# A change to a kernel

A Trainium2 kernel in Tile. Each change is traced through the code before it is run; then its result is given, and at the end why.

## The inputs

From the reference program:

~~~python
D_MODEL = 2048
BATCH = 1
SEQ = 256
DEPTH = 1
N_HEADS = 16
N_KV_GROUPS = 2
HEADS_PER_GROUP = N_HEADS // N_KV_GROUPS
HEAD_DIM = 128
CMP_BLOCK = 32
CMP_STRIDE = 16
CMP_HIDDEN = 2 * HEAD_DIM
SEL_BLOCK = 64
SEL_TOP_N = 16
WINDOW = 512
Q_BLOCK = SEL_BLOCK
FORCE_BONUS = 1e6
CONV_CH = D_MODEL
CONV_WIDTH = 31
FFN_HIDDEN = 256 * ((8 * D_MODEL // 3 + 255) // 256)
FFN_CONV_WIDTH = 3
ADA_SCALE = 0.5
EPS = 1e-6
NEG_INF = -1e30
Q_WIDTH = N_HEADS * HEAD_DIM
KV_WIDTH = N_KV_GROUPS * HEAD_DIM
IN_PROJ_WIDTHS = (Q_WIDTH,) + (KV_WIDTH,) * 6 + (3 * N_HEADS, 2 * CONV_CH, 2 * D_MODEL)
IN_PROJ_WIDTH = sum(IN_PROJ_WIDTHS)
kernel_name = 'nsa_conformer_convffn_hybrid_block'
_drawn_inputs = setup_inputs
def setup_inputs(seed: int = 0) -> dict:
    key = jax.random.key(seed)
    ks = jax.random.split(key, 25)
    L, D = DEPTH, D_MODEL
    def nrm(k, shape, s):
        return jax.random.normal(k, shape, jnp.float32) * s
    return {
        'x': nrm(ks[0], (BATCH, SEQ, D), 1.0),
        'c': nrm(ks[1], (BATCH, D), 1.0),
        'w_ada': nrm(ks[2], (L, D, 6 * D), ADA_SCALE * D ** -0.5),
        'b_ada': nrm(ks[3], (L, 6 * D), 0.01),
        'norm1_g': 1.0 + nrm(ks[4], (L, D), 0.02),
        'w_in': nrm(ks[5], (L, D, IN_PROJ_WIDTH), D ** -0.5),
        'cmp_pe': nrm(ks[6], (L, CMP_BLOCK, HEAD_DIM), 0.1),
        'w_kc1': nrm(ks[7], (L, CMP_BLOCK * HEAD_DIM, CMP_HIDDEN), (CMP_BLOCK * HEAD_DIM) ** -0.5),
        'w_kc2': nrm(ks[8], (L, CMP_HIDDEN, HEAD_DIM), CMP_HIDDEN ** -0.5),
        'w_vc1': nrm(ks[9], (L, CMP_BLOCK * HEAD_DIM, CMP_HIDDEN), (CMP_BLOCK * HEAD_DIM) ** -0.5),
        'w_vc2': nrm(ks[10], (L, CMP_HIDDEN, HEAD_DIM), CMP_HIDDEN ** -0.5),
        'w_o_nsa': nrm(ks[11], (L, Q_WIDTH, D), Q_WIDTH ** -0.5),
        'conv_dw_w': nrm(ks[12], (L, CONV_WIDTH, CONV_CH), CONV_WIDTH ** -0.5),
        'conv_dw_b': nrm(ks[13], (L, CONV_CH), 0.01),
        'conv_ln_g': 1.0 + nrm(ks[14], (L, CONV_CH), 0.02),
        'conv_ln_b': nrm(ks[15], (L, CONV_CH), 0.01),
        'conv_pw_w': nrm(ks[16], (L, CONV_CH, D), CONV_CH ** -0.5),
        'conv_pw_b': nrm(ks[17], (L, D), 0.01),
        'w_out': nrm(ks[18], (L, D, D), D ** -0.5),
        'norm2_g': 1.0 + nrm(ks[19], (L, D), 0.02),
        'ffn_w_up': nrm(ks[20], (L, D, 2 * FFN_HIDDEN), D ** -0.5),
        'ffn_dw_w': nrm(ks[21], (L, FFN_CONV_WIDTH, 2 * FFN_HIDDEN), FFN_CONV_WIDTH ** -0.5),
        'ffn_dw_b': nrm(ks[22], (L, 2 * FFN_HIDDEN), 0.01),
        'ffn_w_down': nrm(ks[23], (L, FFN_HIDDEN, D), FFN_HIDDEN ** -0.5),
        'final_g': 1.0 + nrm(ks[24], (D,), 0.02),
    }
def setup_inputs(seed=0):
    import zlib
    import numpy as np
    out = dict(_drawn_inputs(seed))
    spreads = {}
    factors = {'b_ada': 5.678,
     'norm1_g': 8.0,
     'cmp_pe': 8.0,
     'w_kc1': 6.454,
     'w_kc2': 6.391,
     'conv_dw_b': 36.139,
     'conv_ln_g': 31.516,
     'conv_ln_b': 61.718,
     'conv_pw_b': 45.699,
     'norm2_g': 8.0,
     'ffn_dw_b': 34.149,
     'final_g': 8.158}
    for name, (base, spread) in spreads.items():
        noise = np.random.default_rng([zlib.crc32(name.encode()), seed]).standard_normal(out[name].shape)
        drawn = base * np.exp(spread * noise) if base else spread * noise
        out[name] = jnp.asarray(drawn.astype(out[name].dtype))
    for name, factor in factors.items():
        out[name] = (out[name] * factor).astype(out[name].dtype)
    return out
~~~

## The kernel

This version passes the check below. Parts that the changes do not touch are left out, as marked.

~~~python
from collections import deque
from contextlib import ExitStack
import concourse.bass as bass
import concourse.tile as tile
from concourse import mybir
from concourse.masks import make_identity
from concourse._compat import with_exitstack
F32 = mybir.dt.float32
F32R = mybir.dt.float32r
AF = mybir.ActivationFunctionType
ALU = mybir.AluOpType
AX = mybir.AxisListType
PSUM = bass.MemoryType.PSUM
P = 128
D = 2048
T = 256
NT = T // P
KB = D // P
# ... lines 19 to 25 left out
CW = 31
# ... lines 27 to 35 left out
C_KW = 3072
C_VW = 3328
C_GA = 3632
C_GG = 5680
C_MA = 7728
C_MB = 9776
NGATE = 48
WT = 1024
LN_SILU = 1500
# ... lines 45 to 52 stand in the diff
SB = 8
PACE = 5000
@with_exitstack
def block_kernel(ctx, tc, x, c, w_ada, b_ada, norm1_g, w_in, cmp_pe, w_kc1, w_kc2, w_vc1, w_vc2,
                 w_o_nsa, conv_dw_w, conv_dw_b, conv_ln_g, conv_ln_b, conv_pw_w, conv_pw_b,
                 w_out, norm2_g, ffn_w_up, ffn_dw_w, ffn_dw_b, ffn_w_down, final_g, out):
    nc = tc.nc
    x, out = x[0], out[0]
    w_ada, w_in, w_kc1, w_kc2, w_vc1, w_vc2 = (a[0] for a in (w_ada, w_in, w_kc1, w_kc2, w_vc1, w_vc2))
    w_o_nsa, conv_pw_w, w_out, ffn_w_up, ffn_w_down = (
        a[0] for a in (w_o_nsa, conv_pw_w, w_out, ffn_w_up, ffn_w_down))
    const = ctx.enter_context(tc.tile_pool(name="const", bufs=1))
    wp = ctx.enter_context(tc.tile_pool(name="wp", bufs=3))
    acts = ctx.enter_context(tc.tile_pool(name="acts", bufs=2))
    big = ctx.enter_context(tc.tile_pool(name="big", bufs=3))
    tmp = ctx.enter_context(tc.tile_pool(name="tmp", bufs=4))
    small = ctx.enter_context(tc.tile_pool(name="small", bufs=SB))
    ps_acc = ctx.enter_context(tc.tile_pool(name="ps_acc", bufs=2, space=PSUM))
    ps_t = ctx.enter_context(tc.tile_pool(name="ps_t", bufs=4, space=PSUM))
    n_ = [0]
    def nm(s):
        n_[0] += 1
        return f"{s}_{n_[0]}"
    def t4(shape, dt=F32):
        return tmp.tile(shape, dt, tag="t4", name=nm("t4"))
    def pt(shape):
        return ps_t.tile(shape, F32, tag="pt", name=nm("pt"))
    def sgt(shape):
        return mid.tile(shape, F32, tag="sg", name=nm("sg"), bufs=3)
    def actt():
        return acts.tile([P, KB, 2, T], F32R, tag="act", name=nm("act"))
    def bigt(shape):
# ... lines 85 to 113 stand in the diff
            use(**cost)
            f()
    ident = const.tile([P, P], F32, name="ident")
    make_identity(nc, ident)
    ones = const.tile([P, P], F32, name="ones")
    nc.gpsimd.memset(ones, 1.0)
    def columns(dst, rows, parts):
        v = t4([rows, P])
        r0 = 0
        for a in parts:
            n = a.shape[0]
            nc.sync.dma_start(v[r0:r0 + n, :], a)
            r0 += n
        p_ = pt([P, rows])
        nc.tensor.transpose(p_, v, ident[:rows, :rows])
        nc.vector.tensor_copy(dst, p_)
# ... lines 130 to 132 left out
    cvec = const.tile([P, KB], F32, name="cvec")
    columns(cvec, KB, [blocks_of(c[0])])
    xt = bigt([P, NT, D])
    for t in range(NT):
        nc.sync.dma_start(xt[:, t, :], x[t * P:(t + 1) * P, :])
    cs = const.tile([P, KB], F32, name="cs")
    nc.scalar.activation(cs, cvec, AF.Silu)
    fold = const.tile([P, 32], F32, name="fold")
    nc.vector.tensor_add(fold, ident[:, 0:32], ident[:, 32:64])
    nc.vector.tensor_add(fold, fold, ident[:, 64:96])
    nc.vector.tensor_add(fold, fold, ident[:, 96:128])
    par = const.tile([P, 10, KB], F32, name="par")
    n1g, n2g, cvb, lng, lnb = par[:, 0, :], par[:, 3, :], par[:, 4, :], par[:, 5, :], par[:, 6, :]
    bcol, pwb = (par[:, 1:3, :], par[:, 7:9, :]), par[:, 9, :]
    cw = const.tile([P, CW, KB], F32, name="cw")
    fw = const.tile([P, 4, 2 * FB], F32, name="fw")
    pe = const.tile([P, CMP_BLOCK], F32, name="pe")
    def par_first():
        columns(par[:, 0:3, :].rearrange("p a b -> p (a b)"), 3 * KB, [blocks_of(norm1_g[0]), ball[0], ball[1]])
    def par_rest():
        columns(par[:, 3:, :].rearrange("p a b -> p (a b)"), 7 * KB,
# ... lines 154 to 161 left out
    pars = deque([par_rest] + [lambda i=i: par_conv(i) for i in range(4)] + [lambda i=i: par_ffn(i) for i in range(4)])
    def wtile(src, k0, nk, c0, w):
        raw = wp.tile([P, WT], F32, tag="raw", name=nm("raw"), bufs=4)
        hi = wp.tile([P, WT], F32R, tag="hi", name=nm("hi"))
        lo = wp.tile([P, WT], F32R, tag="lo", name=nm("lo"))
        n = nk * w
        nc.sync.dma_start(raw[:, :n].rearrange("p (k c) -> p k c", c=w),
                          src[k0 * P:(k0 + nk) * P, c0:c0 + w].rearrange("(k p) c -> p k c", p=P))
# ... lines 170 to 185 stand in the diff
        for k, hi, lo in tiles(src, nk, c0, w):
            for t in range(NT):
                o = acc[:, t, :w]
                s = slice(t * P, (t + 1) * P)
                nc.tensor.matmul(o, act[:, k, 0, s], hi, start=k == 0, stop=False)
# ... lines 191 to 208 stand in the diff
            for b in range(2):
                s = slice(b * P, (b + 1) * P)
                nc.tensor.matmul(acc[:, b], hi[:, s], act[:, k], start=k == 0, stop=False, skip_group_check=True)
                nc.tensor.matmul(acc[:, b, 0, :], lo[:, s], act[:, k, 0, :], start=False, stop=k == KB - 1,
                                 skip_group_check=True)
        return acc
    def ada_steps(c0, done, pace):
        box = {}
        def step(k):
            def f():
                raw = wp.tile([P, WT], F32, tag="araw", name=nm("araw"), bufs=2)
                nc.sync.dma_start(raw, w_ada[k * P:(k + 1) * P, c0:c0 + WT])
                if k == 0:
                    acc = box["acc"] = t4([P, WT])
                    nc.vector.tensor_scalar(acc, raw, cs[:, k:k + 1], None, op0=ALU.mult)
                else:
                    acc = box["acc"]
                    nc.vector.scalar_tensor_tensor(acc, raw, cs[:, k:k + 1], acc, op0=ALU.mult, op1=ALU.add)
                if k == KB - 1:
                    done(acc)
            return f
        return [({"dve": 1130, "dma": pace}, step(k)) for k in range(KB)]
    shsc = const.tile([P, 4, KB], F32, name="shsc")
    def to_cols(slot, half):
        def f(acc):
            p_ = pt([P, KB // 2])
            for j in range(KB // 2):
                nc.tensor.matmul(p_[:, j:j + 1], acc[:, j * P:(j + 1) * P], ones[:, 0:1], start=True, stop=True)
            s = slice(half * 8, (half + 1) * 8)
            nc.vector.tensor_add(shsc[:, slot, s], p_, bcol[slot // 2][:, slot % 2, s])
        return f
    def to_bcast(dst, c0, half):
        def f(acc):
            d = dst[:, half * WT:(half + 1) * WT]
            b = b_ada[0:1, c0 + half * WT:c0 + (half + 1) * WT]
            nc.scalar.dma_start(d, bass.AP(tensor=b.tensor, offset=b.offset, ap=[[0, P], [1, WT]]))
            for j in range(2):
                p_ = pt([P, 512])
                nc.tensor.matmul(p_, ones, acc[:, j * 512:(j + 1) * 512], start=True, stop=True)
                nc.vector.tensor_add(d[:, j * 512:(j + 1) * 512], p_, d[:, j * 512:(j + 1) * 512])
        return f
    def rsqrt_cols(ssq, cols, scale):
        v = st(cols)
        nc.vector.tensor_scalar(v, ssq, scale, EPS, op0=ALU.mult, op1=ALU.add)
        s = st(cols)
        nc.scalar.activation(s, v, AF.Sqrt)
        r = st(cols)
        nc.vector.reciprocal(r, s)
        u = st(cols)
        nc.vector.tensor_mul(u, r, r)
        nc.vector.tensor_mul(u, u, v)
        nc.vector.tensor_scalar(u, u, -0.5, 1.5, op0=ALU.mult, op1=ALU.add)
        o = st(cols)
        nc.vector.tensor_mul(o, r, u)
        return o
    def split(dst, src):
        hi, lo = (dst[:, :, 0, :], dst[:, :, 1, :]) if len(dst.shape) == 4 else (dst[:, 0, :], dst[:, 1, :])
        nc.scalar.copy(hi, src)
        nc.vector.tensor_tensor(lo, src, hi, op=ALU.subtract)
    def mod_pair(dst, k, src, a_col, b_col):
        h = t4([P, 2, T])
        for j in range(2):
            nc.scalar.activation(h[:, j, :], src[:, j, :], AF.Identity, bias=b_col[:, k + j:k + j + 1],
# ... lines 272 to 363 stand in the diff
    def conv_blocks(b0, n):
        box = {}
        blk = range(b0, b0 + n)
        def first(b):
            def f():
                if b == b0:
                    box["a"] = cvp.tile([P, n, T], F32, tag="cacc", name=nm("cacc"))
                nc.scalar.activation(box["a"][:, b - b0, :], u[:, b, :], AF.Identity, bias=cvb[:, b:b + 1],
                                     scale=cw[:, CW - 1, b:b + 1])
            return f
        def tap(b, s):
            def f():
                acc = box["a"][:, b - b0, s:]
                nc.vector.scalar_tensor_tensor(acc, u[:, b, :T - s], cw[:, CW - 1 - s, b:b + 1], acc,
                                               op0=ALU.mult, op1=ALU.add)
            return f
        def product(b, s):
            def f():
                if b == b0:
                    box["p"] = cvp.tile([P, n, T], F32, tag="cprod", name=nm("cprod"))
                    if s == 1:
                        nc.gpsimd.memset(box["p"][:, :, 0:1], 0.0)
                nc.scalar.mul(box["p"][:, b - b0, s:], u[:, b, :T - s], cw[:, CW - 1 - s, b:b + 1])
            return f
        def wide(s):
            def f():
                acc, prod = box["a"], box["p"]
                if s == 1:
                    nc.vector.tensor_add(u[:, b0:b0 + n, :], acc, prod)
                else:
                    nc.vector.tensor_add(acc[:, :, s:], acc[:, :, s:], prod[:, :, s:])
            return f
        conv_q.extend(({"act": 600}, first(b)) for b in blk)
        narrow = deque(({"dve": 470}, tap(b, s)) for s in range(2, CW) if s not in WIDE for b in blk)
        each = -(-len(narrow) // len(WIDE))
        for s in WIDE:
            conv_q.extend(({"act": 500}, product(b, s)) for b in blk)
# ... lines 401 to 417 stand in the diff
    kvt = bigt([P, 4, WT])
    kT = kvt[:, 0, :].rearrange("p (g b t) -> p g b t", g=G, b=2)
    vv = kvt[:, 1, :].rearrange("p (b k d) -> p b k d", b=2, k=NT)
    vx = kvt[:, 2, :].rearrange("p (g j d) -> p g j d", g=G, j=4)
    pcT = kvt[:, 3, :].rearrange("p (j t) -> p j t", j=4)
    gates = const.tile([P, NT, 3, H], F32, name="gates")
    kcT = const.tile([P, G, NCMP], F32, name="kcT")
    nc.gpsimd.memset(vx, 0.0)
    def compress(which, w1, w2):
        box = {}
        def blocks(g):
            def f():
                if g == 0:
                    box["f"] = t4([P, CMP_BLOCK, G, NCMP + 1])
                    nc.gpsimd.memset(box["f"][:, :, :, NCMP:], 0.0)
                kv = kcv[:, which * 2 + g, :].rearrange("p (b s) -> p b s", s=CMP_STRIDE)
                for j in range(2):
                    nc.vector.tensor_tensor(
                        box["f"][:, j * CMP_STRIDE:(j + 1) * CMP_STRIDE, g, :NCMP].rearrange("p s b -> p b s"),
                        kv[:, j:j + NCMP, :],
                        pe[:, None, j * CMP_STRIDE:(j + 1) * CMP_STRIDE].to_broadcast([P, NCMP, CMP_STRIDE]), op=ALU.add)
            return f
        def hidden(k0):
            def f():
                if k0 == 0:
                    box["hp"] = pt([P, CMP_HIDDEN])
                raw = wp.tile([P, WT], F32, tag="araw", name=nm("araw"), bufs=2)
                rv = raw.rearrange("p (k c) -> p k c", c=CMP_HIDDEN)
                nc.sync.dma_start(rv, w1[k0 * P:(k0 + 4) * P, :].rearrange("(k p) c -> p k c", p=P))
                for k in range(4):
                    nc.tensor.matmul(box["hp"][32 * k:32 * k + 32, :], box["f"][:, k0 + k].rearrange("p g b -> p (g b)"),
                                     rv[:, k, :], start=k0 == 0, stop=k0 == CMP_BLOCK - 4, skip_group_check=True)
# ... lines 450 to 455 left out
        def flip():
            hq = pt([P, 2, G, NCMP + 1])
            for a in range(2):
                nc.tensor.matmul(hq[:, a].rearrange("p g b -> p (g b)"), box["hs"][:, a * P:(a + 1) * P], fold,
                                 start=True, stop=True)
            if which == 0:
                ht = t4([P, 2, G, NCMP])
                nc.scalar.activation(ht, hq[:, :, :, :NCMP], AF.Silu)
            else:
                ht = t4([P, 2, G, 4, 32])
# ... lines 466 to 469 left out
            box["ht"] = ht
        def project():
            ht, w2t = box["ht"], box["w2"]
            if which == 0:
                o = pt([P, G, NCMP])
# ... lines 475 to 479 left out
            for g in range(G):
                o = pt([P, P])
                for a in range(2):
                    nc.tensor.matmul(o, ht[:, a, g].rearrange("p a b -> p (a b)"), w2t[:, a, :],
                                     start=a == 0, stop=a == 1)
                for j in range(4):
                    nc.vector.tensor_copy(vx[j * 32:(j + 1) * 32, g, j, :], o[j * 32:(j + 1) * 32, :])
        return ([({"dve": 1000}, blocks(g)) for g in range(G)]
# ... lines 488 to 493 stand in the diff
    nc.scalar.copy(kT[:, :, 1, :], kp)
    vp = prod_x(h1, w_in, C_VS, 256)
    nc.scalar.copy(vv[:, 0], vp)
    vp = prod_x(h1, w_in, C_VW, 256 + NGATE)
    nc.scalar.copy(vv[:, 1], vp[:, :, :256])
    nc.scalar.activation(gates.rearrange("p t b h -> p t (b h)"), vp[:, :, 256:], AF.Sigmoid)
    qT = bigt([P, H, T])
    def q_chunk(i):
        qp = prod_w(h1, w_in, C_Q + i * 512, 512)
# ... lines 503 to 505 left out
    drain(heads_q)
# ... lines 507 to 522 left out
    def compressed(g):
        h0 = g * HG
        n = NT * HG
        box = {}
        def scores_c(t):
            def f():
                if t == 0:
                    box["p"] = pt([P, NT, HG, 16])
                for h in range(HG):
                    nc.tensor.matmul(box["p"][:, t, h, :NCMP], qT[:, h0 + h, t * P:(t + 1) * P], kcT[:, g, :],
                                     start=True, stop=True)
# ... lines 534 to 560 left out
        def turn_c():
            p_ = pt([P, 2, T])
# ... lines 563 to 571 left out
    def scores(h):
# ... lines 573 to 582 left out
        for t in range(NT):
# ... lines 584 to 589 left out
            for b in range(2):
                nc.scalar.activation(s[:, b, :n], s[:, b, :n], AF.Exp, bias=nm_[:, 2 * t + b:2 * t + b + 1],
                                     accum_out=sm_[:, 2 * t + b:2 * t + b + 1])
# ... lines 593 to 596 left out
        nc.vector.tensor_tensor(rc.rearrange("p (t b) -> p t b", b=2), rc.rearrange("p (t b) -> p t b", b=2),
                                gates[:, :, 1:3, h], op=ALU.mult)
        held[h] = pr, rc
    def values(h):
        g = h // HG
        pr, rc = held.pop(h)
# ... lines 603 to 606 left out
        op = pt([P, T])
        nc.tensor.matmul(op, vx[:, g, h % 4, :], pcT[:, h // 4, :], start=True, stop=False)
        for b in range(2):
            tp = pt([P, 3, P])
            nc.tensor.transpose(tp[:, 0, :], pr[0][:, b, :P], ident)
            nc.tensor.transpose(tp[:, 1, :], pr[1][:, b, :P], ident)
            nc.tensor.transpose(tp[:, 2, :], pr[1][:, b, P:], ident)
            ts_ = t4([P, 3 * P])
            nc.scalar.copy(ts_, tp.rearrange("p a b -> p (a b)"))
# ... lines 616 to 622 left out
            if h + AHEAD < h0 + n:
                out.append((a, lambda h=h: scores(h + AHEAD)))
            out.append((b, lambda h=h: values(h)))
        return out
    def gate_a(n):
        gp = prod_w(h1, w_in, C_MA + n * 512, 512)
        sg = sgt([P, 4, T])
        nc.scalar.copy(sg, gp)
# ... lines 631 to 639 stand in the diff
    def conv_done():
        cv.__exit__(None, None, None)
        late = ctx.enter_context(tc.tile_pool(name="late", bufs=1))
        gate1["b"] = late.tile([P, D], F32, name="gb", tag="gb")
        for i in range(2):
            ada_q.extendleft(reversed(ada_steps(2 * D + i * WT, to_bcast(gate1["b"], 2 * D, i), 1500)))
    conv_q.append(({}, conv_done))
    lb = {}
    def half_sum(dst, a):
        nc.vector.tensor_add(a[:, 0:2, :], a[:, 0:2, :], a[:, 2:4, :])
        nc.vector.tensor_add(dst, a[:, 0, :], a[:, 1, :])
    def ln_mean1():
        lb["a"] = t4([P, 4, T])
        nc.vector.tensor_add(lb["a"], u[:, 0:4, :], u[:, 4:8, :])
    def ln_mean2():
# ... lines 655 to 657 left out
    def ln_mean4():
        half_sum(lb["a"][:, 0, :], lb["a"])
        mp = pt([P, T])
        nc.tensor.matmul(mp, ones, lb["a"][:, 0, :], start=True, stop=True)
        lb["m"] = mp
        lb["q"] = t4([P, 4, T])
    def ln_centre(j):
        def f():
            v = u[:, 4 * j:4 * j + 4, :]
            nc.vector.scalar_tensor_tensor(v, lb["m"][:, None, :].to_broadcast([P, 4, T]), -1.0 / D, v,
                                           op0=ALU.mult, op1=ALU.add)
            s4 = t4([P, 4, T])
            nc.scalar.activation(s4, v, AF.Square)
            half_sum(lb["q"][:, j, :], s4)
        return f
    def ln_var():
        q = lb["q"]
        half_sum(q[:, 0, :], q)
        vp = pt([P, T])
        nc.tensor.matmul(vp, ones, q[:, 0, :], start=True, stop=True)
        ve = t4([P, 4, T])
# ... lines 679 to 683 left out
        nc.vector.tensor_scalar(ve[:, 3, :], ve[:, 3, :], -0.5, 1.5, op0=ALU.mult, op1=ALU.add)
        nc.vector.tensor_mul(ve[:, 3, :], ve[:, 3, :], ve[:, 2, :])
        lb["r"] = ve[:, 3, :]
    def ln_scale(j):
        def f():
            v = u[:, 4 * j:4 * j + 4, :]
            nc.vector.tensor_tensor(v, v, lb["r"][:, None, :].to_broadcast([P, 4, T]), op=ALU.mult)
        return f
    def ln_silu(b0):
        def f():
            for b in range(b0, b0 + 2):
                nc.scalar.activation(u[:, b, :], u[:, b, :], AF.Silu, bias=lnb[:, b:b + 1], scale=lng[:, b:b + 1])
        return f
    def ln_split(j):
        def f():
            if j == 0:
                lb["uT"] = actt()
            s = slice(4 * j, 4 * j + 4)
            split(lb["uT"][:, s], u[:, s, :])
        return f
    conv_q.extend(({"dve": d, "act": a}, f) for d, a, f in
                  [(1130, 0, ln_mean1), (1130, 0, ln_mean2), (1130, 0, ln_mean3), (900, 0, ln_mean4)]
                  + [(2000, 1050, ln_centre(j)) for j in range(4)] + [(3000, 1700, ln_var)]
                  + [(1130, 0, ln_scale(0))]
                  + [i for j in range(4) for i in [(1130, 0, ln_scale(j + 1))] * (j < 3)
                     + [(0, LN_SILU, ln_silu(4 * j)), (0, LN_SILU, ln_silu(4 * j + 2))]])
    merged = bigt([P, KB, T])
    for n in range(4):
        sg = sga[n] if n < 3 else gate_a(n)
        nc.scalar.activation(sg, sg, AF.Sigmoid)
        yp = prod_w(oT, w_o_nsa, n * 512, 512)
        nc.vector.tensor_mul(merged[:, 4 * n:4 * n + 4, :], yp, sg)
        use(dve=1130, act=1050)
    conv_q.extend(({"dve": LN_SPLIT, "act": LN_SPLIT}, ln_split(j)) for j in range(4))
    hurry = [(dict(cost, dma=1500), f) for cost, f in ada_q]
    ada_q.clear()
    ada_q.extend(hurry)
    gbs = bigt([P, KB, T])
    for n in range(4):
        gp = prod_w(h1, w_in, C_MB + n * 512, 512)
        nc.scalar.activation(gbs[:, 4 * n:4 * n + 4, :], gp, AF.Sigmoid)
        use(act=1050)
    drain(conv_q)
    uT, g1b = lb["uT"], gate1["b"]
    mT = actt()
    for n in range(4):
        yp = prod_w(uT, conv_pw_w, n * 512, 512)
        for j in range(0, 4, 2):
            b = 4 * n + j
            s = slice(b, b + 2)
            for i in range(2):
                nc.vector.scalar_tensor_tensor(gbs[:, b + i, :], yp[:, j + i, :], pwb[:, b + i:b + i + 1], gbs[:, b + i, :],
                                               op0=ALU.add, op1=ALU.mult)
            nc.vector.tensor_add(merged[:, s, :], merged[:, s, :], gbs[:, s, :])
            split(mT[:, s], merged[:, s, :])
        use(dve=3600, act=1100)
    while len(ada_q) > KB:
        ada_q.popleft()[1]()
    x2 = bigt([P, NT, D])
    for t in range(NT):
        nc.scalar.dma_start(x2[:, t, :], x[t * P:(t + 1) * P, :])
    CHUNKS = ((0, 512), (512, 512), (1024, 512), (1536, 256), (1792, 256))
    NC_ = len(CHUNKS)
    def residual(pp, c0, w, ss, i):
        s = slice(c0, c0 + w)
        y = t4([P, NT, w])
        scr = t4([P, NT, w])
        for t in range(NT):
            nc.vector.tensor_tensor(y[:, t, :], pp[:, t, :], g1b[:, s], op=ALU.mult)
            nc.vector.tensor_add(x2[:, t, s], x2[:, t, s], y[:, t, :])
            nc.scalar.activation(scr[:, t, :], x2[:, t, s], AF.Square, accum_out=ss[:, t * NC_ + i:t * NC_ + i + 1])
        if i == 0:
            warm = st(1)
            nc.scalar.activation(warm, ss[:, 0:1], AF.Sqrt)
        use(dve=4.8 * w, act=2.6 * w)
    ss2 = st(NT * NC_)
    for i, (c0, w) in enumerate(CHUNKS):
        residual(prod_x(mT, w_out, c0, w), c0, w, ss2, i)
    drain(ada_q)
    nc.vector.scalar_tensor_tensor(ag[:, 1, :], shsc[:, 3, :], 1.0, n2g, op0=ALU.add, op1=ALU.mult)
    s2 = st(NT)
    nc.vector.reduce_sum(s2, ss2.rearrange("p (t n) -> p t n", n=NC_), axis=AX.X)
    r = rsqrt_cols(s2, NT, 1.0 / D)
    xh = bigt([P, NT, D])
    h2 = actt()
    for k in range(0, KB, 2):
        p_ = pt([P, 2, T])
        c2 = slice(k * P, (k + 2) * P)
        for t in range(NT):
            nc.vector.tensor_scalar(xh[:, t, c2], x2[:, t, c2], r[:, t:t + 1], None, op0=ALU.mult)
# ... lines 774 to 777 left out
    load.update(pe=0.0, dve=0.0, act=0.0, dma=0.0)
# ... lines 779 to 793 left out
        use(act=1600, dve=2200)
    aT = actt()
    def gate_sum(n):
        def f():
            s = slice(n * 512, (n + 1) * 512)
            nc.vector.tensor_mul(ysum[:, :, s], ysum[:, :, s], g1b[:, None, s].to_broadcast([P, NT, 512]))
            nc.vector.tensor_add(x2[:, :, s], x2[:, :, s], ysum[:, :, s])
        return ({"dve": 2260}, f)
    for part, (b0, nb) in enumerate(((0, 16), (16, 16), (32, 12))):
# ... lines 803 to 815 left out
        if part == 2:
            drain(ada_q)
            ss = st(NT * NC_)
        for i, (c0, w) in enumerate(CHUNKS):
# ... lines 820 to 829 left out
    s2 = st(NT)
# ... lines 831 to 835 left out
        for c0, c1, eng in ((0, 640, nc.vector), (640, 1280, nc.scalar), (1280, s.start, nc.vector)):
# ... lines 837 to 857 left out
    for i, (shape, dtype) in enumerate(_OUTS):
# ... lines 859 to 865 left out
~~~

## The check

Each version is built for the chip and then run in the instruction-level simulator with its race detector on. The run must end, and the outputs must be finite and agree with the reference within bounds. A version can fail by a data race, a semaphore race, a deadlock, NaN or inf, wrong values, a read of memory that it has not written, or a refusal by the build. The simulator fills memory that was never written with NaN and refuses most reads of bytes that still belong to an earlier tile. Tile gives a tile its slot at its first write; tiles of one tag take their slots in the order in which the code first writes them, while other ready work may be reordered; a deadlock over slots is found when the kernel is built. The race detector takes semaphore waits and drains, with what follows from them, as order. Queue order serves between TensorE's matmuls and transposes, except in the row-tile case below; on another engine it does not order a compute instruction's write after an earlier compute instruction's read, whatever the distance. It also counts as data races, when nothing orders them, two engines on one PSUM bank and 32-partition quadrant, reads included; two matmuls from different row tiles of one tiling mode into one bank and quadrant; and two Pool instructions in which different Q7 cores both read or both write the same 16 partitions, the cores being counted from each operand's start partition. A wait on an engine's compute instruction covers its earlier compute instructions. Most reads of SBUF or PSUM bytes last written under another tensor's name are refused, padding included.

## Change 1, to the kernel above

~~~diff
--- before.py
+++ after.py
@@ -45,8 +45,6 @@
 LN_SPLIT = 2500
 LAG = 2
 CP = 1500
-DF = 1.0
-WEND = 25
 TL = 1
 HP = 300
 AHEAD = 1
@@ -85,29 +83,37 @@
         return big.tile(shape, F32, tag="big", name=nm("big"))
     def st(cols, rows=P):
         return small.tile([rows, cols], F32, tag="st", name=nm("st"), padded_shape=[P, 16])
-    queues = [deque(), deque(), deque()]
-    heads_q, conv_q, ada_q = queues
+    heads_q, conv_q, ada_q = deque(), deque(), deque()
     load = {"pe": 0.0, "dve": 0.0, "act": 0.0, "dma": 0.0}
     los = deque(maxlen=LAG)
+    share = [0.0, 0.0]
+    def deal(n):
+        share[:] = len(heads_q) / n, 0.0
     def use(**t):
         for k, v in t.items():
             load[k] += v
     def tick():
+        share[1] += share[0]
+        while heads_q and share[1] >= 1.0:
+            share[1] -= 1.0
+            give(heads_q)
         for e in ("dve", "act", "dma"):
-            load[e] = max(load[e], load["pe"] / DF - 8000.0)
+            load[e] = max(load[e], load["pe"] - 8000.0)
         go = True
         while go:
             go = False
-            for q in queues:
-                if q and all(load[e] * DF <= load["pe"] for e in q[0][0]):
-                    cost, f = q.popleft()
-                    use(**cost)
-                    with ExitStack() as es:
-                        es.enter_context(tc.issue_after(los[0]))
-                        if q is heads_q and HP:
-                            es.enter_context(tc.high_priority(HP))
-                        f()
+            for q in (conv_q, ada_q):
+                if q and all(load[e] <= load["pe"] for e in q[0][0]):
+                    give(q)
                     go = True
+    def give(q):
+        cost, f = q.popleft()
+        use(**cost)
+        with ExitStack() as es:
+            es.enter_context(tc.issue_after(los[0]))
+            if q is heads_q:
+                es.enter_context(tc.high_priority(HP))
+            f()
     def drain(q):
         while q:
             cost, f = q.popleft()
@@ -170,16 +176,16 @@
         with tc.high_priority():
             nc.scalar.copy(hi[:, :n], raw[:, :n])
             los.append(nc.vector.tensor_tensor(lo[:, :n], raw[:, :n], hi[:, :n], op=ALU.subtract).ins)
-        use(dma=1.43 * n, act=190 + n / 1.2, dve=60 + n / 0.96)
+        use(dma=1.43 * n, act=190 + n / 1.2, dve=150 + n / 0.96)
         return (hi[:, :n].rearrange("p (k c) -> p k c", c=w), lo[:, :n].rearrange("p (k c) -> p k c", c=w))
-    def tiles(src, nk, c0, w):
+    def tiles(src, nk, c0, w, first=0):
         step = WT // w
-        for k0 in range(0, nk, step):
-            m = min(step, nk - k0)
+        for k0 in range(first, first + nk, step):
+            m = min(step, first + nk - k0)
             hi, lo = wtile(src, k0, m, c0, w)
             for k in range(m):
                 yield k0 + k, hi[:, k, :], lo[:, k, :]
-            use(pe=m * w * 2.53)
+            use(pe=m * w * 2.75)
             tick()
     def prod_x(act, src, c0, w, nk=KB):
         acc = ps_acc.tile([P, NT, 512], F32, tag="acc", name=nm("accx"))
@@ -191,18 +197,22 @@
                 nc.tensor.matmul(o, act[:, k, 0, s], lo, start=False, stop=False)
                 nc.tensor.matmul(o, act[:, k, 1, s], hi, start=False, stop=k == nk - 1)
         return acc[:, :, :w]
-    def prod_w(act, src, c0, w, nk=KB):
-        nb = w // P
-        acc = ps_acc.tile([P, 4, T], F32, tag="acc", name=nm("accw"))
-        for k, hi, lo in tiles(src, nk, c0, w):
+    def sum_w(acc, act, src, c0, first, nk, begin, end):
+        nb = acc.shape[1]
+        for k, hi, lo in tiles(src, nk, c0, nb * P, first):
             for b in range(nb):
                 s = slice(b * P, (b + 1) * P)
-                last = k == nk - 1 and (b % 2 == 1 or b == nb - 1)
-                nc.tensor.matmul(acc[:, b, :], hi[:, s], act[:, k, 0, :], start=k == 0 and b % 2 == 0, stop=False,
-                                 skip_group_check=True)
+                last = end and k == first + nk - 1 and (b % 2 == 1 or b == nb - 1)
+                nc.tensor.matmul(acc[:, b, :], hi[:, s], act[:, k, 0, :], start=begin and k == first and b % 2 == 0,
+                                 stop=False, skip_group_check=True)
                 nc.tensor.matmul(acc[:, b, :], hi[:, s], act[:, k, 1, :], start=False, stop=False, skip_group_check=True)
                 nc.tensor.matmul(acc[:, b, :], lo[:, s], act[:, k, 0, :], start=False, stop=last, skip_group_check=True)
-        return acc[:, :nb, :]
+    def acc_w():
+        return ps_acc.tile([P, 4, T], F32, tag="acc", name=nm("accw"))
+    def prod_w(act, src, c0, w):
+        acc = acc_w()[:, :w // P, :]
+        sum_w(acc, act, src, c0, 0, KB, True, True)
+        return acc
     def prod_p(act, src, c0):
         acc = ps_acc.tile([P, 2, 2, T], F32, tag="acc", name=nm("accp"))
         for k, hi, lo in tiles(src, KB, c0, 2 * P):
@@ -272,92 +282,150 @@
                                  scale=a_col[:, k + j:k + j + 1])
         split(dst[:, k:k + 2], h)
     ag = const.tile([P, 2, KB], F32, name="ag")
-    par_first()
-    ss = st(NT * 2)
-    for t in range(NT):
-        for j in range(2):
-            scr = t4([P, WT])
-            nc.scalar.activation(scr, xt[:, t, j * WT:(j + 1) * WT], AF.Square, accum_out=ss[:, 2 * t + j:2 * t + j + 1])
-    s2 = st(NT)
-    nc.vector.reduce_sum(s2, ss.rearrange("p (t n) -> p t n", n=2), axis=AX.X)
-    r = rsqrt_cols(s2, NT, 1.0 / D)
-    xh = bigt([P, NT, D])
-    for t in range(NT):
-        nc.vector.tensor_scalar(xh[:, t, :], xt[:, t, :], r[:, t:t + 1], None, op0=ALU.mult)
-    xhT = bigt([P, KB, T])
-    for k in range(0, KB, 2):
-        p_ = pt([P, 2, T])
-        for j in range(2):
-            for t in range(NT):
-                nc.tensor.transpose(p_[:, j, t * P:(t + 1) * P], xh[:, t, (k + j) * P:(k + j + 1) * P], ident)
-        nc.scalar.copy(xhT[:, k:k + 2, :], p_)
     h1 = actt()
-    NA = 7
-    u = bigt([P, KB, T])
+    NQ = 4
+    KQ = KB // NQ
+    QW = KQ * P
     ada_v = w_ada[:, :2 * D].rearrange("(k p) (s c) -> p k s c", p=P, s=2)
-    def ada_group(j):
-        p_ = pt([P, 2, T])
-        for n in range(8):
-            side, k = n // 4, n % 4 * 4
-            own = n % 3 == 2
-            raw = (wp if own else first).tile([P, 4, T], F32, tag="araw", name=nm("araw"), bufs=2 if own else 4)
-            nc.sync.dma_start(raw, ada_v[:, k:k + 4, side, j * T:(j + 1) * T])
-            for i in range(4):
-                nc.tensor.matmul(p_[32 * i:32 * i + 32, side, :], cz[:, k + i, :], raw[:, i, :], start=k == 0,
-                                 stop=k == KB - 4, skip_group_check=True)
-            yield
-        acc = t4([P, 2, T])
-        nc.scalar.copy(acc, p_)
+    def modulate(j, cols):
         p_ = pt([P, 4])
-        for i in range(4):
-            nc.tensor.matmul(p_[:, i:i + 1], acc[:, i // 2, (i % 2) * P:(i % 2 + 1) * P], ones[:, 0:1], start=True, stop=True)
+        for i, v in enumerate(cols):
+            nc.tensor.matmul(p_[:, i:i + 1], v, ones[:, 0:1], start=True, stop=True)
         s = slice(2 * j, 2 * j + 2)
         nc.vector.tensor_add(shsc[:, 0:2, s], p_.rearrange("p (s c) -> p s c", s=2), bcol[0][:, :, s])
         nc.vector.scalar_tensor_tensor(ag[:, 0, s], shsc[:, 1, s], 1.0, n1g[:, s], op0=ALU.add, op1=ALU.mult)
         mod_pair(h1, 2 * j, xhT[:, s, :], ag[:, 0, :], shsc[:, 0, :])
-        yield
-    acc_g = ps_acc.tile([P, 4, T], F32, tag="acc", name="acc_g")
-    acc_a = ps_acc.tile([P, 4, T], F32, tag="acc", name="acc_a")
-    acc_x = [pt([P, 2, T]) for _ in range(3)]
-    def first_out(which, b):
-        if b < 4:
-            return (acc_g, acc_a)[which][:, b, :], b % 2
-        if b < 6:
-            return acc_x[which][:, b - 4, :], b - 4
-        return acc_x[2][:, which, :], which
-    def glu_first(k, which):
-        hi, lo = wtile(w_in, k, 1, (C_GG, C_GA)[which], NA * P)
-        for b in range(NA):
-            o, second = first_out(which, b)
-            s = slice(b * P, (b + 1) * P)
-            nc.tensor.matmul(o, hi[:, 0, s], h1[:, k, 0, :], start=k == 0 and not second, stop=False, skip_group_check=True)
-            nc.tensor.matmul(o, hi[:, 0, s], h1[:, k, 1, :], start=False, stop=False, skip_group_check=True)
-            nc.tensor.matmul(o, lo[:, 0, s], h1[:, k, 0, :], start=False, stop=k == KB - 1, skip_group_check=True)
+    def halves(v):
+        return [v[:, :P], v[:, P:]]
+    def glu_out(q, n, acc):
+        s = slice(4 * (n // 2), 4 * (n // 2) + 4)
+        dst = (gl, u)[n % 2]
+        if q == 0:
+            nc.scalar.copy(dst[:, s, :], acc)
+            return
+        nc.vector.tensor_add(dst[:, s, :], dst[:, s, :], acc)
+        use(dve=1220)
+        if q == NQ - 1 and n % 2 == 0:
+            nc.scalar.activation(gl[:, s, :], gl[:, s, :], AF.Sigmoid)
+            use(act=1050)
+        elif q == NQ - 1:
+            nc.vector.tensor_mul(u[:, s, :], u[:, s, :], gl[:, s, :])
+            use(dve=1220)
+    def glu_c0(n):
+        return (C_GG, C_GA)[n % 2] + n // 2 * 512
     with tc.tile_pool(name="first", bufs=4) as first:
         cz = first.tile([P, KB, 32], F32, name="cz", bufs=1)
         nc.gpsimd.memset(cz, 0.0)
         nc.vector.tensor_copy(cz[:, :, 0], cs)
-        stream = (x for j in range(KB // 2) for x in ada_group(j))
-        sent = 0
-        for n in range(2 * KB):
-            while sent < 9 * KB // 2 and sent < 9 + 63 * (n + 1) / WEND:
-                next(stream)
-                sent += 1
-            glu_first(n // 2, n % 2)
-            if n % 3 == 2 and pars:
-                pars.popleft()()
-        for _ in stream:
+        seen = [0]
+        def ada_raw(shape):
+            seen[0] += 1
+            own = seen[0] % 3 == 0
+            return (wp if own else first).tile(shape, F32, tag="araw", name=nm("araw"), bufs=2 if own else 4)
+        def ada_pe(box, j, side):
+            for k in range(0, KB, 4):
+                raw = ada_raw([P, 4, T])
+                nc.sync.dma_start(raw, ada_v[:, k:k + 4, side, j * T:(j + 1) * T])
+                if k == 0:
+                    box[side, j] = pt([P, T])
+                for i in range(4):
+                    nc.tensor.matmul(box[side, j][32 * i:32 * i + 32, :], cz[:, k + i, :], raw[:, i, :], start=k == 0,
+                                     stop=k == KB - 4, skip_group_check=True)
+                if k == KB - 4:
+                    acc = t4([P, T])
+                    nc.scalar.copy(acc, box[side, j])
+                    box[side, j] = acc
+                yield
+        def ada_dve(box, q, side):
+            for k in range(0, KB, 2):
+                raw = ada_raw([P, 2, QW])
+                nc.sync.dma_start(raw, ada_v[:, k:k + 2, side, q * QW:(q + 1) * QW])
+                for i in range(2):
+                    if k + i == 0:
+                        box[side] = first.tile([P, QW], F32, tag="asum", name=nm("asum"), bufs=2)
+                        nc.vector.tensor_scalar(box[side], raw[:, i, :], cs[:, 0:1], None, op0=ALU.mult)
+                    else:
+                        nc.vector.scalar_tensor_tensor(box[side], raw[:, i, :], cs[:, k + i:k + i + 1], box[side],
+                                                       op0=ALU.mult, op1=ALU.add)
+                yield
+        def ada_quarter(q):
+            box = {}
+            js = range(q * KQ // 2, (q + 1) * KQ // 2)
+            turns = [ada_dve(box, q, 1), (x for j in js for x in ada_pe(box, j, 0))]
+            for _ in range(8):
+                for g in turns:
+                    next(g)
+                    yield
+            for g in turns:
+                for _ in g:
+                    pass
+            for n, j in enumerate(js):
+                modulate(j, halves(box[0, j]) + halves(box[1][:, n * T:(n + 1) * T]))
+                yield
+        def ada_lead(j):
+            box = {}
+            for side in range(2):
+                yield from ada_pe(box, j, side)
+            modulate(j, halves(box[0, j]) + halves(box[1, j]))
+            yield
+        par_first()
+        lead = ada_lead(0)
+        for _ in range(4):
+            next(lead)
+        ss = st(NT * 2)
+        for t in range(NT):
+            for j in range(2):
+                scr = t4([P, WT])
+                nc.scalar.activation(scr, xt[:, t, j * WT:(j + 1) * WT], AF.Square,
+                                     accum_out=ss[:, 2 * t + j:2 * t + j + 1])
+        s2 = st(NT)
+        nc.vector.reduce_sum(s2, ss.rearrange("p (t n) -> p t n", n=2), axis=AX.X)
+        r = rsqrt_cols(s2, NT, 1.0 / D)
+        xh = bigt([P, NT, D])
+        xhT = bigt([P, KB, T])
+        for k in range(0, KB, 2):
+            p_ = pt([P, 2, T])
+            if k % 4 == 0:
+                c4 = slice(k * P, (k + 4) * P)
+                for t in range(NT):
+                    nc.vector.tensor_scalar(xh[:, t, c4], xt[:, t, c4], r[:, t:t + 1], None, op0=ALU.mult)
+            for j in range(2):
+                for t in range(NT):
+                    nc.tensor.transpose(p_[:, j, t * P:(t + 1) * P], xh[:, t, (k + j) * P:(k + j + 1) * P], ident)
+            nc.scalar.copy(xhT[:, k:k + 2, :], p_)
+        for _ in lead:
             pass
+        u = bigt([P, KB, T])
+        gl = bigt([P, KB, T])
+        for q in range(NQ - 1):
+            box = {}
+            if q == 0:
+                lead = ada_lead(1)
+                for n in range(2):
+                    box[n] = acc_w()
+                    for _ in range(4):
+                        next(lead)
+                    sum_w(box[n], h1, w_in, glu_c0(n), 0, 2, True, False)
+                for _ in lead:
+                    pass
+            stream = ada_quarter(q + 1)
+            for n in range(8):
+                if n in box:
+                    acc = box.pop(n)
+                    sum_w(acc, h1, w_in, glu_c0(n), 2, 2, False, True)
+                else:
+                    acc = acc_w()
+                    sum_w(acc, h1, w_in, glu_c0(n), q * KQ, KQ, True, True)
+                glu_out(q, n, acc)
+                for _ in range(3):
+                    next(stream, None)
+                if pars:
+                    pars.popleft()()
+            for _ in stream:
+                pass
     mid = ctx.enter_context(tc.tile_pool(name="mid", bufs=1))
     while pars:
         pars.popleft()()
-    def glu(dst, gps, aps):
-        sg = sgt(list(gps.shape))
-        nc.scalar.activation(sg, gps, AF.Sigmoid)
-        nc.vector.tensor_mul(dst, aps, sg)
-    glu(u[:, 0:4, :], acc_g, acc_a)
-    glu(u[:, 4:6, :], acc_x[0], acc_x[1])
-    glu(u[:, 6, :], acc_x[2][:, 0, :], acc_x[2][:, 1, :])
     cv = tc.tile_pool(name="cv", bufs=1)
     cvp = cv.__enter__()
     WIDE = (3, 5, 7, 9, 11, 13, 15, 17, 19, 21, 23, 25, 27, 29, 30, 1)
@@ -401,17 +469,18 @@
             conv_q.extend(narrow.popleft() for _ in range(min(each, len(narrow))))
             conv_q.append(({"dve": 170 + n * 265}, wide(s)))
     load.update(pe=0.0, dve=0.0, act=0.0, dma=0.0)
-    for b, n in ((0, 3), (3, 3), (6, 1)):
-        conv_blocks(b, n)
     for i in range(4):
         ada_q.extend(ada_steps(3 * D + i * WT, to_cols(2 + i // 2, i % 2), PACE))
-    for b in range(NA, KB, 3):
-        gps = prod_w(h1, w_in, C_GG + b * P, 384)
-        sg = sgt([P, 3, T])
-        nc.scalar.activation(sg, gps, AF.Sigmoid)
-        aps = prod_w(h1, w_in, C_GA + b * P, 384)
-        nc.vector.tensor_mul(u[:, b:b + 3, :], aps, sg)
-        conv_blocks(b, 3)
+    done = 0
+    for n in range(8):
+        acc = acc_w()
+        sum_w(acc, h1, w_in, glu_c0(n), (NQ - 1) * KQ, KQ, True, True)
+        glu_out(NQ - 1, n, acc)
+        there = 2 * n + 2 if n % 2 else 0
+        while done + 3 <= there:
+            conv_blocks(done, 3)
+            done += 3
+    conv_blocks(done, KB - done)
     kcv = sgt([P, 4, T])
     kcp = prod_w(h1, w_in, C_KC, 512)
     nc.scalar.copy(kcv, kcp)
@@ -488,6 +557,7 @@
                 + [({"pe": 440, "dma": CP}, hidden(k0)) for k0 in range(0, CMP_BLOCK, 4)]
                 + [({"act": 500}, act), ({"dve": 300, "act": 300, "pe": 430}, flip), ({"dve": 800, "pe": 1000}, project)])
     heads_q.extend(compress(0, w_kc1, w_kc2) + compress(1, w_vc1, w_vc2))
+    deal(32)
     kp = prod_w(h1, w_in, C_KS, 256)
     nc.scalar.copy(kT[:, :, 0, :], kp)
     kp = prod_w(h1, w_in, C_KW, 256)
@@ -631,9 +701,11 @@
         return sg
     with tc.tile_pool(name="attn", bufs=2) as attn:
         heads_q.extend(compressed(0) + heads(0, HG))
+        deal(18)
         q_chunk(2)
         q_chunk(3)
         heads_q.extend(compressed(1) + heads(HG, HG))
+        deal(23)
         sga = [gate_a(n) for n in range(3)]
         drain(heads_q)
     gate1 = {}
~~~

### Trace

1. Hunks in order.
- Constants: `DF` and `WEND` go.
- Scheduler: `deal`, `share` and `give` pace `heads_q` by count. Only emission order changes.
- `tiles` gains `first`, and the cost numbers change.
- `sum_w` and `acc_w` split out of `prod_w`. They touch tag `acc` (2 slots) and the start/stop flags.
- Prologue: new `modulate`, `glu_out`, `ada_pe`, `ada_dve` and `ada_quarter`. These touch tags `araw`, `asum`, `pt` (4), `t4` (4) and `big` (3, new tile `gl`). `glu` goes.
- Last GLU quarter, with new `conv_blocks` calls.
- `deal(32)`, `deal(18)`, `deal(23)`.

2. `sum_w` flags. `acc` is [128,4,256] fp32, which is 4 KiB or two banks. Blocks 0,1 share bank A and blocks 2,3 share bank B.
- `start=begin and k == first and b % 2 == 0` starts once per bank. The Trainium skill, "PSUM — Partial Sum Buffer", states that a start clears the bits of the whole bank on the quadrants written, so block 1 overwrites on its first matmul.
- For q=0, n=0,1 the sum is split into k=0,1 with `begin` and k=2,3 without. Between the halves only `pt` tiles and the other `acc` slot get starts, so the bits survive.
- `prod_w` with w=256 gives nb=2 and `nb * P`=256.
- For w=512, step=2. At first=12 the loop gives k0=12,14, so k reaches 15.

3. Coverage of the GLU. `glu_c0(n)` steps by 512 for n//2=0..3, which gives 2048 columns per side.
- Quarters q=0,1,2 run in the pool block and q=3 runs after it, so k covers 0..15.
- At q=0, `nc.scalar.copy(dst[:, s, :], acc)` writes all 16 blocks of `gl` (n even) and `u` (n odd) before any add.
- At q=3 the even n applies the Sigmoid before the odd n multiplies, so the result is a·sigmoid(g).

4. `h1` writers before readers.
- `ada_lead(0)` ends before the loop and writes k=0,1.
- `ada_lead(1)` gives 4+4 yields in the n loop, and its trailing loop writes k=2,3 before the second halves.
- `ada_quarter(q+1)` yields 16+2 times against 24 `next` calls. It modulates j=2,3, then 4,5, then 6,7, each before quarter q+1 is emitted.
- `ada_dve` yields 8 times and the PE generator yields 2×4, so no bare `next(g)` runs dry.

5. Ada columns.
- For q=1, `box[1]` covers columns 512..1023. With n=0 it takes 512..767, which are blocks 4,5 and so j=2.
- `cols` is side 0 halves then side 1 halves, the order that `"p (s c) -> p s c"` expects.
- The DVE sum is a per-partition partial, and the `ones[:, 0:1]` matmul sums over partitions.
- In `ada_pe` each quadrant `32 * i` gets its own start at k=0. All four share one row tile, K=128.
- `cz` is zeroed by the memset, so all 128 rows of the copied tile are written.
- Every PSUM read is on ScalarE or VectorE with at most one PSUM input.

6. `big` slots (3). First writes run xt, xh, xhT, gl (n=0), u (n=1).
- gl needs xt released, and u needs xh released. Both are last read in the transposing loop, which depends on neither.
- `xhT` is last read by `modulate(7)` and `gl` by the multiply at q=3, n=7.
- `kvt`'s memset therefore gets xhT's slot, and `qT` gets gl's.
- The later order of allocations equals the old one with `u` live.

7. `acc` slots. `box[0]` and `box[1]` hold both. The second half of n=0 needs `modulate(1)`, which uses only `pt`, `t4` and `araw`. It frees slot 0 through `glu_out`, so n=2 can proceed.

8. `pt` slots (4).
- `box[0,0]` is written and copied out within the first four yields, ahead of the eight transpose tiles.
- In a quarter at most one `ada_pe` tile is open, plus short-lived ones from `columns` and `modulate`.

9. `t4` slots (4). Could held copies block `mod_pair`'s `h`?
- Lead 0: the side 0 copy is held from the fourth yield. The `scr` tiles rotate through the other three slots and free at once. Side 1 takes a second slot and `h` a third.
- Quarter 1: `box[0,2]` is copied at yield 8 (after n=2) and `box[0,3]` at yield 16. Both `modulate` calls come at yields 17 and 18 (n=5).
- That is two held tiles plus `h`, and `box[0,2]` is free after two matmuls. The `v` tiles of `pars` depend only on DMA, `pt` and `ident`.
- Slots come from a free pool, so the peak of 3 held tiles fits in 4.

10. `asum` and `araw`.
- `asum` has 2 slots and one tile per quarter, released by the second `modulate`.
- Raw shapes [128,4,256] and [128,2,512] are both 4 KiB, equal to the `wp` tag size.
- Each raw tile's readers follow its DMA directly and wait on nothing later.
- Space: `first` gains 2×2 KiB, to 16+2+4=22 KiB. Fixed pools are wp 16+12+12+8=48, acts 64, big 48 and tmp 16, which is 176 KiB. With `const` at about 6 KiB that gives about 204 KiB of roughly 208.
- In bytes: 180224+22528=202752. `const` is ident 512, ones 512, cvec 64, cs 64, fold 128, par 640, cw 1984, fw 1408 (FB=44), pe 128, shsc 256, ag 128, gates 384 and kcT 120, which is 6328. `small` is 512. The total is 209592 against about 208 KiB.
- The unchanged later phase holds `mid` at 12 KiB plus `cv` or `attn`, whose sizes are partly left out. Const tiles in the omitted lines are not counted, so the margin of about 3.3 KiB is not exact.

11. Conv scheduling. `there` is 4, 8, 12, 16 at n=1,3,5,7.
- The calls are (0,3) at n=1, (3,3) at n=3, (6,3) and (9,3) at n=5, (12,3) at n=7, then (15,1).
- Each block lies below `there`, so its multiply is already emitted.
- n≤3 keeps `cacc` and `cprod` at their size. `cvb` and `cw` come from `pars`, all 9 of which are popped during q=0 and q=1.

12. Paced `heads_q`. `give` now ignores load, so do items run before their inputs are emitted?
- `compress` items need `kcv`, which is written before `deal(32)`. `share` is 0 until then.
- Ticks after `deal(32)`: 4+4+4+6 (w=304, step 3) plus 8+8 for two q chunks gives 34, which is at least 32. `drain(heads_q)` follows.
- Group 0 needs q chunks 0,1, and group 1 is queued after chunk 3.
- FIFO order is kept. The stale rate acts on an empty queue after the final drain.

13. Slot pressure from the new interleaving with `conv_q`. The `ln_*` items hold one `pt` tile and up to three `t4` tiles.
- They are queued after `drain(heads_q)`, so they never overlap attention.
- Conv items use only `cvp`. Ada steps hold one `t4` for 16 steps, with `araw` rotating.
- During `compress`, `box["f"]`, the ada accumulator and `hs`/`ht`/`w2` share four `t4` slots. The `act` step and the attention bodies are left out, so that peak cannot be formed.
- All three queues stay FIFO, and each ada step depends only on its own DMA.

14. Weighing. No traced step reaches a fault. Tile generates the semaphores for every new access. The riskiest new access is the accumulation resumed by `sum_w(acc, h1, w_in, glu_c0(n), 2, 2, False, True)`. It is closed by `box[n] = acc_w()` keeping both banks to itself between the halves. The open risks are the thin SBUF margin of step 10 and the `t4` peak of step 13. The forecast is a pass.

Verdict before the run: it passes the check (chance of passing: 72 in 100).

### Result

The version read memory that it had not written, or went out of bounds.

~~~text
RuntimeError: Attempt to read data for sbuf tensor gb_9052 (id: 1096) accessed memory that's potentially conflicting with
  - cacc_1041_7248 (line 438, id: 886)
  - cacc_1173_8391 (line 438, id: 1013)
~~~

## Trying a fix

The message refuses a read of `gb_9052` on bytes last written as `cacc_1041_7248` and `cacc_1173_8391`. `conv_done` puts `gb` over the closed `cv` pool and queues its 32 steps by `extendleft`, so half 1 precedes half 0, with older steps behind. `while len(ada_q) > KB` leaves 16 steps, safe only if at least 16 older ones remain. Otherwise half 0 stays queued, and `residual` can read columns 0 to 511, bytes 0 to 2047, inside `cacc`'s 3072. The likely trigger is `use(pe=m * w * 2.75)`: a 1024-column tile's spare DMA credit grows from 1127 to 1352, so older steps leave sooner. A repair must emit every `gb` step before `residual`, under any pacing. Emptying the queue there does so without undoing the new costs.

~~~diff
--- before.py
+++ after.py
@@ -810,5 +810,5 @@
             split(mT[:, s], merged[:, s, :])
         use(dve=3600, act=1100)
-    while len(ada_q) > KB:
+    while ada_q:
         ada_q.popleft()[1]()
     x2 = bigt([P, NT, D])
~~~

With the queue emptied, both calls of `to_bcast` have written `gb` before the first `residual` is emitted, so Tile sees the dependence. At most 16 more steps are emitted there; they rotate through two `araw` slots and hold one `t4` accumulator, which is released before `y` and `scr` need slots. No SBUF is added, and the later `drain(ada_q)` finds an empty queue. The remaining risk is a second fault in later lines that this read hid. Chance of passing: 86 in 100.

The patched version passed the check.

The pass bears out the cause: with every queued step emitted before `residual`, the refused read is gone; the patched version was not run on a chip. The patch cures it, but gives up spreading later `ada_q` steps over the `w_out` products. "safe only if at least 16 older ones remain" is false: ticks may already have emitted both halves. "1127" should be 1126. "hold one `t4` accumulator" omits a part-summed older group's. The trigger is a guess: costs are left out, and the same diff cuts the GLU ticks after `load.update` from 48 to 16, which works the other way.

## Why change 1 failed

The rule is program order: a write emitted after a read cannot feed it, and Tile orders only accesses that have been emitted. The kernel before the change had the same length-based guard and was likely protected only by its pacing; no run shows how many older steps were left in either version. A chip would likely multiply by stale convolution sums (not run).

The trace in hindsight. No step visited `conv_done` or `while len(ada_q) > KB`. Step 1 noted "Only emission order changes" and step 12 asked whether items run before their inputs, but only for `heads_q`. `ada_q` is paced by the same `load` figures that the diff altered, and its outputs were assumed to be emitted before their readers.

Step 13 is false in "All three queues stay FIFO": `ada_q.extendleft(...)` puts 32 steps ahead of what remains of the 64. The rest of that sentence, "each ada step depends only on its own DMA", is false too: steps after `k == 0` add into `box["acc"]`, and the step at `KB - 1` calls `done`, which in `to_bcast` also needs `pt` slots and a DMA of `b_ada`.

Following `g1b` back to `to_bcast` would have shown a flush that depends on a leftover count, which no line enforces. The exact leftover needs costs that are left out, but the read and its guard were printed and should have ranked above the risks in step 14. The byte total (209592) and tick count (34) recount correctly. Step 10 is false in "plus `cv` or `attn`": `conv_done`, which closes `cv`, is queued after the `attn` block, so both pools are open in that block.

To carry over. When a change alters the cost figures or pacing of deferred-emission queues, follow every tile written by a queued step to its first reader. Check that the flush before that reader guarantees the write, and does not rest on a queue length whose contents no line fixes.
